# A change to a kernel

A Trainium2 kernel in raw Bass. Each change is traced through the code before it is run; then its result is given, and at the end why.

## The inputs

From the reference program:

~~~python
D_MODEL = 1024
BATCH = 1
SEQ = 1024
DEPTH = 2
DEC_BATCH = 8
DEC_SEQ = 4
PAST_LEN = 4096
PAGE_SIZE = 128
EPS = 1e-6
POOL_GROUPS = 4
POOL_GC = 64
POOL_W = POOL_GROUPS * POOL_GC
POOL_WINDOWS = (2, 4, 8, 16)
POOL_BUF = 15
MLA_H = 8
Q_LORA = 256
KV_LORA = 128
NOPE = 64
ROPE_DIM = 32
V_DIM = 64
MLA_W = MLA_H * V_DIM
ROPE_BASE = 10000.0
MLA_SCALE = (NOPE + ROPE_DIM) ** -0.5
Q_BLOCK = 128
GLA_H = 4
GLA_DK = 32
GLA_DV = 64
GLA_W = GLA_H * GLA_DV
GATE_RANK = 16
GATE_TAU = 16.0
GLA_CHUNK = 64
IN_WIDTHS = (POOL_W, Q_LORA, KV_LORA, ROPE_DIM, GLA_H * GLA_DK, GLA_H * GLA_DK, GLA_W, GATE_RANK, GLA_W)
IN_SPLITS = tuple(int(s) for s in np.cumsum(IN_WIDTHS)[:-1])
P_IN = sum(IN_WIDTHS)
MIX_W = POOL_W + MLA_W + GLA_W
N_MEM = 256
X_H = 4
X_HD = 128
X_W = X_H * X_HD
N_GROUPS = 4
EXP_PER_GROUP = 8
N_EXPERTS = N_GROUPS * EXP_PER_GROUP
TOP_K = 2
D_EXPERT = 256
MOE_BLOCK = 128
kernel_name = 'hybrid_pool_mla_gla_hiermoe_step'
~~~

The reference program's inputs, by name, type and shape:

~~~text
x_prompt: float32 [1, 1024, 1024]
x_sample: float32 [8, 4, 1024]
mem_prompt: float32 [1, 256, 1024]
cache_ckv: float32 [2, 320, 128, 128]
cache_kpe: float32 [2, 320, 128, 32]
page_table: int32 [8, 32]
state_pool: float32 [2, 8, 15, 256]
state_gla: float32 [2, 8, 4, 32, 64]
cache_mem_k: float32 [2, 8, 256, 4, 128]
cache_mem_v: float32 [2, 8, 256, 4, 128]
g_mix: float32 [2, 1024]
w_in: float32 [2, 1024, 1456]
w_pool: float32 [2, 4, 64, 64]
pool_scale: float32 [2, 256]
g_qn: float32 [2, 256]
w_uq: float32 [2, 256, 768]
g_kvn: float32 [2, 128]
w_uk: float32 [2, 128, 8, 64]
w_uv: float32 [2, 128, 8, 64]
w_gk2: float32 [2, 16, 128]
b_gk: float32 [2, 128]
g_gla: float32 [2, 64]
w_out: float32 [2, 1024, 1024]
g_x: float32 [2, 1024]
g_mem: float32 [2, 1024]
w_xq: float32 [2, 1024, 512]
w_xk: float32 [2, 1024, 512]
w_xv: float32 [2, 1024, 512]
w_xo: float32 [2, 512, 1024]
g_ffn: float32 [2, 1024]
w_rg: float32 [2, 1024, 4]
b_rg: float32 [2, 4]
w_re: float32 [2, 1024, 32]
b_re: float32 [2, 32]
w_eg: float32 [2, 32, 1024, 256]
w_eu: float32 [2, 32, 1024, 256]
w_ed: float32 [2, 32, 256, 1024]
g_final: float32 [1024]
~~~

## The kernel

This version passes the check below. Parts that the changes do not touch are left out, as marked.

~~~python
from contextlib import ExitStack
import numpy as np
import concourse.bass as bass
from concourse import mybir
F32 = mybir.dt.float32
I32 = mybir.dt.int32
U8 = mybir.dt.uint8
ALU = mybir.AluOpType
ACT = mybir.ActivationFunctionType
AX = mybir.AxisListType.X
P = 128
DEPTH, D, SEQ, DB, DT = 2, 1024, 1024, 8, 4
KT = D // P
ND = DB * DT
TOK = SEQ + ND
# ... lines 16 to 18 left out
EPS = 1e-6
H, NOPE, ROPE, VD = 8, 64, 32, 64
QK = NOPE + ROPE
MLA_SCALE = float(QK) ** -0.5
# ... lines 23 to 28 left out
PAST = PAGES * PAGE
KROW = 32
BLK = PAST // P
XH, XHD, NMEM = 4, 128, 256
X_SCALE = float(XHD) ** -0.5
NG, EPG, NE, DE = 4, 8, 32, 256
CAP = 128
OVER = 16
NBLK = NE + OVER
WE = KT * 2 * DE + DE // P * D
NR = NG + NE
# ... lines 40 to 46 stand in the diff
IN_MT, OUT_MT, XK_MT, XQ_MT, XO_MT = 8, 8, 4, 4, 8
RING = 4
RING_USES = IN_MT + OUT_MT + XK_MT + XQ_MT + XO_MT // 2
_c = {}
# ... lines 51 to 57 stand in the diff
_v = {}
_at = 0
for _n, _w in (("g_mix", 8), ("g_x", 8), ("g_ffn", 8), ("g_mem", 8), ("g_qn", 2), ("g_kvn", 1), ("b_gk", 1),
# ... lines 61 to 64 left out
def constants():
    c = np.zeros((P, NCONST), np.float32)
    def put(name, a):
        at, w = _c[name]
        c[:, at:at + w] = np.asarray(a, np.float32).reshape(-1, w) if np.ndim(a) == 2 else a
    i = np.arange(P)
    put("ident", np.eye(P))
    put("ones", 1.0)
    put("causal", np.where(i[None, :] <= i[:, None], 0.0, NEG))
# ... lines 74 to 83 stand in the diff
    put("colbatch", np.broadcast_to(col.reshape(1, -1), (P, DB * ND)))
    w = np.array([[WINDOWS[2 * k + p // 64] for k in range(2)] for p in range(P)], np.float32)
    put("pool_inv", 1.0 / w)
    n = np.arange(1, 17, dtype=np.float32)[None, None, :]
    put("pool_fix", (w[:, :, None] / np.minimum(n, w[:, :, None])).reshape(P, -1))
    put("iota32", np.broadcast_to(np.arange(NE)[None, :] - NE, (P, NE)))
# ... lines 90 to 95 stand in the diff
    ang = (pos[None, :] * inv[:, None].astype(np.float32)).astype(np.float32)
    cos, sin = np.cos(ang), np.sin(ang)
    rope = np.stack([np.concatenate([cos, cos]), np.concatenate([-sin, sin])], 1).astype(np.float32)
    s, t = np.arange(P)[:, None], np.arange(P)[None, :]
    masks = [((s // (2 * z) == t // (2 * z)) & (s % (2 * z) < z) & (t % (2 * z) >= z)) for z in LEVELS]
    return c, rope, np.stack(masks, 1).astype(np.float32)
def build(nc, ins, outs):
    with ExitStack() as ctx:
# ... lines 104 to 106 left out
        def sem(name):
            s = ctx.enter_context(nc.semaphore(name))
            sems.append(s)
            return s
# ... lines 111 to 116 left out
        W = KT * TOK
        pages, page_i, page_f = sb("pages", [P, DB], I32), sb("page_i", [P, DB], I32), sb("page_f", [P, DB])
        nmax = sb("nmax", [P, 2, 2])
# ... lines 120 to 123 left out
        ps = ctx.enter_context(nc.psum_tensor("ps", [P, 8, 512], F32))
        def view(at, *shape):
            n = int(np.prod(shape))
            v = arena[:, at:at + n]
            names = [f"a{k}" for k in range(len(shape))]
            if len(shape) == 1:
                return v
            return v.rearrange(f"p ({' '.join(names)}) -> p {' '.join(names)}",
                               **{n_: s for n_, s in zip(names[1:], shape[1:])})
        MIX, XN, PR, VG = 0, W, 2 * W, 3 * W
        SC = 3 * W + (NT + 1) * 512
        def con(name, rows=P):
            at, w = _c[name]
            return consts[0:rows, at:at + w]
# ... lines 138 to 140 left out
        ident, ones = con("ident"), con("ones")
        mix = view(MIX, KT, TOK)
# ... lines 143 to 153 left out
        dsum = view(MIX + 7 * TOK + 304, 2, 2, DB, POOL_BUF + DT)
        wpool = view(SC, 2, P)
        wgk = view(MIX + 4928, P)
        q_h = view(XN, 2, TOK)
# ... lines 158 to 164 stand in the diff
        qswap = view(S2, TOK)
        pt = view(S2 + TOK, 2, 512)
        w_h = view(S2 + TOK + 1024, 2, 384)
# ... lines 168 to 171 left out
        ckv_new, kr_new, ckv_tok = view(keep, ND), view(keep + 32, ND), view(keep + 64, P)
# ... lines 173 to 185 left out
        g_eb, g_ek = ([view(S2 + at + k, P) for at in (256, 2336)] for k in (0, P))
        g_qe, g_kt, g_ktt = view(S2 + 512, 2, P), view(S2 + 768, 2, P), view(S2 + 1024, 2, P)
        g_o, g_sq, g_tmp = view(S2 + 1280, 2, GW), view(S2 + 1792, GW), view(S2 + 2048, GW)
        g_last, g_ms = view(S2 + 2304, 2, DB), view(S2 + 2320, 2, GH)
# ... lines 190 to 199 stand in the diff
        mem_r, mv = view(SC + 6144, NMEM), view(MIX + 7 * TOK, 2, 512)
        qt, xon = view(XN, 2, XH, P), view(XN + 1024, 2, XH, XHD)
        kd, vd = view(XN + 2048, 2, XH, NMEM), view(XN + 4096, 2, 2, 512)
        d_qm = view(XN + 6144, XH, DB, ND)
# ... lines 204 to 211 left out
        e_all, oh1, oh2, both, r_tmp, rank = (view(R + 324 + 288 * k, NT + 1, NE) for k in range(6))
# ... lines 213 to 236 left out
        act_step, dve_step, pool_step = sem("act_step"), sem("dve_step"), sem("pool_step")
# ... lines 238 to 252 left out
        at_done, at_free, g_spread = sem("at_done"), sem("at_free"), sem("g_spread")
        kt_done, kt_evac, st_done, st_ready = sem("kt_done"), sem("kt_evac"), sem("st_done"), sem("st_ready")
# ... lines 255 to 263 stand in the diff
        mstd_ready, mnorm_ready, mv_done, mv_evac = sem("mstd_ready"), sem("mnorm_ready"), sem("mv_done"), sem("mv_evac")
        qt_ready = sem("qt_ready")
# ... lines 266 to 285 left out
            def mark(self, ins):
                self.n += 1
                return ins.then_inc(self.sem, 1)
            def sync(self):
                self.eng.wait_ge(self.sem, self.n)
# ... lines 291 to 430 left out
        def _(pe):
            pe.wait_ge(setup, 80)
            with pe.Fori(0, DEPTH) as l:
# ... lines 434 to 509 left out
                def proj(q, k, b):
                    bank = 4 + b
# ... lines 512 to 545 left out
                with pe.Fori(0, H // 2) as i:
                    for p in range(2):
# ... lines 548 to 563 left out
                        def values(qb, used):
                            for g, s in enumerate(used):
                                pe.wait_ge(tp_free[s % 2], n9 + s // 2 + 1)
                                for kb in range(4 * g, min(4 * g + 4, qb + 1)):
                                    if qb % 4 == 0 and kb == 0:
                                        pe.wait_ge(y_free, 4 * i + 2 * p + qb // 4 + 1)
                                    mm = pe.matmul(ps[:, 6 + qb // 4, (qb % 4) * P:(qb % 4 + 1) * P], v_h[:, p, kb, :],
                                                   pt[:, s % 2, (kb - 4 * g) * P:(kb - 4 * g + 1) * P],
                                                   start=kb == 0, stop=kb == qb)
                            if qb % 4 == 3:
                                mm.then_inc(y_done, 1)
# ... lines 575 to 594 left out
                pe.sem_inc(at_done, 1)
                pe.sem_inc(o_done, 1)
                def levels(p, first, w, idx):
                    for j, lv in enumerate(idx):
                        pe.wait_ge(at_free, first + j + 1)
# ... lines 600 to 603 left out
                def tile(i, p):
# ... lines 605 to 614 left out
                    pe.transpose(ps[:, 7, 0:P], g_kt[:, p, :], ident).then_inc(kt_done, 1)
# ... lines 616 to 637 left out
                pe.transpose(ps[0:ND, 7, 0:P], g_kt[:, 0, 0:ND], ident).then_inc(kt_done, 1)
# ... lines 639 to 653 left out
                pe.wait_ge(o_norm, NT + 2)
                pe.wait_ge(ot_evac, NT + 2)
                for k in range(2):
# ... lines 657 to 724 stand in the diff
                stage_end(pe, 4)
                linear(1, IN_MT, 2, mix)
# ... lines 727 to 916 left out
        def _(act):
            step = Steps(act, act_step)
            act.wait_ge(setup, 80)
            with act.Fori(0, DEPTH) as l:
# ... lines 921 to 927 left out
                def roots(src, r, width, count, base, ready, done):
                    for c in range(count):
                        act.wait_ge(ready, base + c + 1)
                        act.activation(r[:, c * width:(c + 1) * width], src[:, c, 0:width], ACT.Sqrt,
                                       bias=EPS).then_inc(done, 1)
# ... lines 933 to 947 left out
                act.activation(rstd[:, 1, :].rearrange("p (c n) -> p c n", c=NCH), ps[:, NCH:2 * NCH, 0:CH], ACT.Sqrt,
                               bias=EPS).then_inc(lat_std, 1)
# ... lines 950 to 952 left out
                for t in range(NT + 1):
# ... lines 954 to 959 left out
                    if t == 2:
                        act.wait_ge(z_done, 1)
                        act.wait_ge(kr_ready, 1)
                        act.activation(la.rearrange("p (c n) -> p c n", c=NCH), ps[:, 0:NCH, 0:CH], ACT.Identity,
                                       bias=gain("b_gk")).then_inc(z_evac, 1)
# ... lines 965 to 1016 left out
                act.wait_ge(w_full[0], 16 * (H // 2 + 1))
                act.wait_ge(w_full[1], 16 * (H // 2 + 1))
                act.sem_inc(o_evac, 2)
                act.sem_inc(ot_evac, 1)
                def exps(n, p, w, lv):
# ... lines 1022 to 1026 left out
                    if w == P:
                        step.mark(act.activation(g_ek[p], g_b[:, p, :], ACT.Exp, scale=-1.0, bias=g_b[:, p, P - 1:P]))
                        act.activation(g_last[:, p, 0:1], g_b[:, p, P - 1:P], ACT.Exp).then_inc(g_exp, 1)
                    else:
                        step.mark(act.activation(g_ek[0][:, 0:w], g_ek[0][:, 0:w], ACT.Exp))
                        act.activation(g_last[:, 0, :], g_b[:, 0, 0:ND].rearrange("p (b t) -> p b t", b=DB)[:, :, DT - 1], ACT.Exp).then_inc(g_exp, 1)
                def take_kt(n, p, w):
                    act.wait_ge(kt_done, n)
                    act.activation(g_ktt[0:w, p, :], ps[0:w, 7, 0:P], ACT.Copy).then_inc(kt_evac, 1)
                def take_o(n, p, w):
                    act.wait_ge(o_done, n + 1)
                    act.activation(g_o[0:w, p, :], ps[0:w, 4 + p, 0:GW], ACT.Copy).then_inc(o_evac, 1)
                    act.wait_ge(o_sum, n)
                    act.activation(g_ms[0:w, 1, :], g_ms[0:w, 0, :], ACT.Sqrt, bias=EPS, scale=1.0 / GV).then_inc(o_root, 1)
                def take_ot(n, w, cols):
                    act.wait_ge(ot_done, n)
                    act.activation(mix[:, 6:8, cols], ps[:, 6, 0:2 * w].rearrange("p (k t) -> p k t", k=2), ACT.Copy,
                                   scale=gain("g_gla")).then_inc(ot_evac, 1)
# ... lines 1045 to 1048 left out
                act.activation(g_last[:, 0, 0:1], g_b[:, 0, P - 1:P], ACT.Exp).then_inc(g_exp, 1)
# ... lines 1050 to 1067 left out
                for h in range(GH):
                    rows, cols = slice(GK * h, GK * (h + 1)), slice(GV * h, GV * (h + 1))
                    act.dma_start(outs["gla_p"][bass.ds(l, 1), h].rearrange("a k v -> (a k) v"), state[rows, cols]).then_inc(states_stored, 16)
                    act.dma_start(outs["gla_s"][bass.ds(l, 1), :, h].rearrange("a b k v -> (a k) b v"), d_state[rows, :, cols]).then_inc(states_stored, 16)
                act.wait_ge(states_stored, 16 * (DB + 4 + 2 * GH))
# ... lines 1073 to 1093 stand in the diff
                stage_end(act, 4)
                act.wait_ge(mem_full, 16)
                act.activation(mem_sq, mem, ACT.Square, scale=D ** -0.5).then_inc(msq_ready, 1)
                for k in range(KT):
                    if k == RING:
                        act.wait_ge(mssq_ready, 1)
                        act.activation(mem_r, ps[:, 6, 0:NMEM], ACT.Sqrt, bias=EPS).then_inc(mstd_ready, 1)
# ... lines 1101 to 1103 left out
                for j in range(XK_MT):
                    act.wait_ge(lin_done, IN_MT + OUT_MT + j + 1)
                    act.activation(mk[:, j, :], ps[:, (j % 2) * NCH, 0:NMEM], ACT.Copy).then_inc(lin_evac, 1)
                for t in range(2):
                    act.wait_ge(mv_done, t + 1)
                    act.activation(mv[:, t, :], ps[:, 6 + t, :], ACT.Copy).then_inc(mv_evac, 1)
# ... lines 1110 to 1114 left out
                def x_exps(n, p, w):
                    act.wait_ge(xm_ready, n)
                    for h in range(XH):
                        last = act.activation(px[0:w, p, h, :], ps[0:w, 2 * p + h // 2, (h % 2) * NMEM:(h % 2 + 1) * NMEM], ACT.Exp,
                                              bias=xm[0:w, p, 4 + h:5 + h], scale=X_SCALE, accum_out=xm[0:w, p, 8 + h:9 + h])
                    last.then_inc(xp_ready, 1)
                def keep_pt(n, p):
                    for g in range(2):
                        act.wait_ge(xt_done, 2 * n + g + 1)
                        act.activation(pxt[:, p, g, :], ps[:, 4 + g, :], ACT.Copy).then_inc(xt_evac, 1)
# ... lines 1125 to 1140 left out
                for c, tok in chunks:
                    act.wait_ge(lg_done, c + 1)
                    act.activation(lgt[0:NR, tok], ps[0:NR, c, 0:CH], ACT.Identity, bias=gain("b_r", 0, NR)).then_inc(lg_evac, 1)
                def keep_rows(t):
# ... lines 1145 to 1149 left out
                    act.activation(xr[0:m, t % 4, :].rearrange("p (a n) -> p a n", a=2), ps[0:m, b:b + 2, :], ACT.Copy).then_inc(xr_evac, 1)
# ... lines 1151 to 1153 left out
                act.activation(r_exp, r_exp, ACT.Exp).then_inc(rx_out, 1)
# ... lines 1155 to 1157 left out
                def gate_exp(n):
                    act.wait_ge(gu_done, n + 1)
                    act.activation(h_e, ps[:, 2, 0:DE], ACT.Exp, scale=-1.0).then_inc(ge_ready, 1)
                def keep_h(n, p):
                    act.wait_ge(ht_done, n + 1)
                    act.activation(h_t[:, p].rearrange("p k t -> p (k t)"), ps[:, 6, 0:DE], ACT.Copy).then_inc(ht_evac, 1)
# ... lines 1164 to 1212 left out
        def _(dve):
# ... lines 1214 to 1217 left out
            with dve.Fori(0, DEPTH) as l:
# ... lines 1219 to 1274 left out
                dve.tensor_tensor(kr[64:96, :], kr[64:96, :], kswap[64:96, :], ALU.add).then_inc(kr_ready, 1)
                dve.wait_ge(lat_std, 1)
                step(dve.reciprocal(rstd[:, 0, :], rstd[:, 0, :]))
                dve.reciprocal(rstd[:, 1, :], rstd[:, 1, :]).then_inc(lat_norm, 1)
# ... lines 1279 to 1303 left out
                dve.sem_inc(y_free, 2)
# ... lines 1305 to 1307 left out
                def max_of(qb, item):
# ... lines 1309 to 1311 left out
                    dve.tensor_scalar(nmax[:, qb % 2, 1:2], nmax[:, qb % 2, 0:1], -MLA_SCALE, None, ALU.mult).then_inc(nmax_ready, 1)
                def piece(p, k, b, tp, h):
                    dve.wait_ge(tp_done, tp)
                    if k < 3:
                        tok = (slice(0, 512), slice(512, 1024), slice(SEQ, TOK))[k]
                        src, dst = ps[0:QK, 4 + b, 0:tok.stop - tok.start], q_h[0:QK, p, tok]
                        dve.tensor_copy(dst, src).then_inc(tp_free[b], 1)
                    elif k < 5:
                        tok = (slice(0, 512), slice(512, 1024))[k - 3]
# ... lines 1321 to 1327 stand in the diff
                    src = q_h[64:96, p, SEQ:TOK].rearrange("p (b t) -> p b t", b=DB)
                    for j in range(4):
                        step.mark(dve.tensor_copy(qpe_dec[32 * j:32 * j + 32, :, j, bass.ds(DT * h, DT)], src))
                    step.mark(dve.tensor_copy(qpe_new[64:96, :, bass.ds(DT * h, DT)], src))
# ... lines 1332 to 1380 left out
                def take_levels(n8, p, w, order):
                    for j, lv in enumerate(order):
                        dve.wait_ge(at_done, n8 + j + 1 + 1)
                        src = ps[0:w, j % 4, 0:GH * w].rearrange("p (h t) -> p h t", h=GH)
                        dst = g_att[0:w, p, :, 0:w]
# ... lines 1386 to 1391 left out
                def norm_o(n, p, w, gate):
                    dve.wait_ge(o_evac, n + 2)
                    step(dve.tensor_tensor(g_sq[0:w, :], g_o[0:w, p, :], g_o[0:w, p, :], ALU.mult))
                    dve.tensor_reduce(g_ms[0:w, 0, :], g_sq[0:w, :].rearrange("p (h v) -> p h v", h=GH), AX, ALU.add).then_inc(o_sum, 1)
# ... lines 1396 to 1413 left out
                with dve.Fori(0, NT // 2) as i:
                    for p in range(2):
# ... lines 1416 to 1420 left out
                        for j, lv in enumerate([NL - 1] + list(range(NL - 1))):
                            dve.wait_ge(at_done, taken + j + 1 + 1)
                            dve.sem_inc(turn, 1)
# ... lines 1424 to 1430 left out
                            dve.sem_inc(turn, 1)
# ... lines 1432 to 1437 left out
                        dve.scalar_tensor_tensor(out=state, in0=state, scalar=g_last[:, p, 0:1], in1=g_tmp,
                                                 op0=ALU.mult, op1=ALU.add).then_inc(st_ready, 1)
# ... lines 1440 to 1464 left out
                dve.tensor_tensor(d_kt[0:ND], g_ktt[0:ND, 0, :].unsqueeze(1).broadcast_to([ND, DB, P]),
                                  con("rowbatch", ND).unsqueeze(2).broadcast_to([ND, DB, P]), ALU.mult).then_inc(dkt_ready, 1)
                norm_o(NT + 1, 0, ND, vg[0:ND, NT, GW:512])
                for b in range(DB):
# ... lines 1469 to 1471 left out
                    dve.scalar_tensor_tensor(out=d_state[:, b, :], in0=d_state[:, b, :], scalar=g_last[:, 0, b:b + 1], in1=g_tmp,
                                             op0=ALU.mult, op1=ALU.add).then_inc(st_ready, 1)
# ... lines 1474 to 1533 stand in the diff
                def add_linear(tiles, first, at=0):
                    for j in range(tiles):
                        dve.wait_ge(lin_done, first + j + 1)
                        xs = x[:, at + j, :].rearrange("p (c n) -> p c n", c=NCH)
                        dve.tensor_tensor(xs, xs, ps[:, (j % 2) * NCH:(j % 2 + 1) * NCH, 0:CH], ALU.add).then_inc(lin_evac, 1)
# ... lines 1539 to 1563 left out
                def x_norm(n, p, w):
                    dve.wait_ge(xv_done, n)
                    step.sync()
                    dve.tensor_tensor(xon[0:w, p], ps[0:w, 6, :].rearrange("p (h v) -> p h v", h=XH),
                                      xm[0:w, p, 12:16].unsqueeze(2).broadcast_to([w, XH, XHD]), ALU.mult).then_inc(xon_ready, 1)
                def x_keep(n, w, dst):
                    dve.wait_ge(xot_done, n)
                    dve.tensor_copy(dst, ps[:, 7, 0:XH * w].rearrange("p (h t) -> p h t", h=XH)).then_inc(xot_evac, 1)
# ... lines 1572 to 1618 left out
                    step(dve.tensor_tensor(tmp, onehot, every(con("iota32")[:, 0:n]), ALU.mult))
# ... lines 1620 to 1653 left out
                step.mark(dve.tensor_scalar(base, con("iota32"), float(CAP), float(CAP * NE), ALU.mult, ALU.add))
                step(dve.tensor_tensor(jump, oend, nov, ALU.subtract))
                step(dve.tensor_tensor(jump, jump, con("iota32"), ALU.subtract))
# ... lines 1657 to 1727 left out
        def _(pool):
# ... lines 1729 to 1732 left out
            step(pool.tensor_tensor(page_f[:, :], page_f[:, :], con("pmod").broadcast_to([P, DB]), ALU.add))
# ... lines 1734 to 1736 left out
            pool.dma_start(slots.rearrange("(p n) (f c) -> p (n f) c", p=P, c=512),
                           zeros.unsqueeze(1).broadcast_to([P, NBLK * CAP // P * 2, 512])).then_inc(slots_clear, 16)
            with pool.Fori(0, DEPTH) as l:
# ... lines 1740 to 1746 left out
                def rope_q(p, n):
# ... lines 1748 to 1751 left out
                    pool.tensor_tensor(q_h[64:96, p, :], q_h[64:96, p, :], qswap[64:96, :], ALU.add).then_inc(q_rope, 1)
# ... lines 1753 to 1764 left out
                pool.sem_inc(g_pool, 1)
                scale_mask = con("headmask").unsqueeze(2).broadcast_to([P, GH, P])
                def prepare(n, p, cols):
                    q, k = pr[:, 6, cols], pr[:, 7, cols]
                    pool.tensor_tensor(g_q0[:, p], q.unsqueeze(1).broadcast_to([P, GH, P]), scale_mask, ALU.mult).then_inc(g_spread, 1)
# ... lines 1770 to 1789 left out
                pool.memset(d_state, 0.0).then_inc(ds_clear, 1)
                stage_end(pool, 3)
# ... lines 1792 to 1804 stand in the diff
                stage_end(pool, 5)
                stage_end(pool, 6)
# ... lines 1807 to 1818 left out
                pool.sem_inc(qt_ready, 1)
# ... lines 1820 to 1832 left out
                pool.sem_inc(rows_ready, 1)
# ... lines 1834 to 1848 left out
def layout(i):
# ... lines 1850 to 1852 left out
    def tiles(w, m=P):
# ... lines 1854 to 1858 left out
    at = np.cumsum([0, 256, 256, 128, ROPE, 128, 128, GW, 16, GW])
# ... lines 1860 to 1881 left out
    def put(name, a):
        at, n = _v[name]
        a = np.broadcast_to(a.reshape(-1, a.shape[-1]), (L, a.shape[-1]))
        v[:, :, at:at + n] = a.reshape(L, n, P).transpose(0, 2, 1)
# ... lines 1886 to 1925 left out
    return tuple(np.ascontiguousarray(a) for a in got)
~~~

## The check

Each version is built for the chip and then run in the instruction-level simulator with its race detector on. The run must end, and the outputs must be finite and agree with the reference within bounds. A version can fail by a data race, a semaphore race, a deadlock, NaN or inf, wrong values, a read of memory that it has not written, or a refusal by the build. The simulator fills memory that was never written with NaN and refuses most reads of bytes that still belong to an earlier tile. The race detector takes semaphore waits and drains, with what follows from them, as order. Queue order serves between TensorE's matmuls and transposes, except in the row-tile case below; on another engine it does not order a compute instruction's write after an earlier compute instruction's read, whatever the distance. It also counts as data races, when nothing orders them, two engines on one PSUM bank and 32-partition quadrant, reads included; two matmuls from different row tiles of one tiling mode into one bank and quadrant; and two Pool instructions in which different Q7 cores both read or both write the same 16 partitions, the cores being counted from each operand's start partition. A wait on an engine's compute instruction covers its earlier compute instructions. Most reads of SBUF or PSUM bytes last written under another tensor's name are refused, padding included.

## Change 1, to the kernel above

~~~diff
--- before.py
+++ after.py
@@ -40,7 +40,7 @@
 NEG = -1e30
 SCRATCH = 6640
 DSPLIT = 5
-NSLOT, NGR = 4, BLK // 4
+NSLOT = 3
 NPHYS = 320
 NXQ = (NT + 1) * P
 LOG_SCALE = float(np.log(GK ** -0.5))
@@ -51,7 +51,7 @@
 _at = 0
 for _n, _w in (("ident", 128), ("ones", 128), ("causal", 128), ("below", 128), ("headmask", GH), ("bdmask", GW),
                ("newmask", DB * ND), ("rowbatch", DB), ("colbatch", DB * ND), ("pool_inv", 2), ("pool_fix", 32),
-               ("iota32", 32), ("steps128", 8), ("pmod", 1), ("over", OVER)):
+               ("iota32", 32), ("steps128", 8), ("pmod", 1), ("over", OVER), ("sel", ND)):
     _c[_n] = (_at, _w)
     _at += _w
 NCONST = _at
@@ -74,10 +74,10 @@
     put("below", (i[:, None] < i[None, :]).astype(np.float32))
     put("headmask", (i[:, None] // GK == np.arange(GH)[None, :]) * np.float32(GK ** -0.5))
     put("bdmask", (i[:, None] // GK == np.arange(GW)[None, :] // GV).astype(np.float32))
-    key = np.arange(P)[:, None, None]
+    key = np.arange(ND)[None, None, :]
     b = np.arange(DB)[None, :, None]
-    t = (np.arange(ND) % DT)[None, None, :]
-    ok = (key // DT == b) & (key % DT <= t) & (key < ND)
+    t = (np.arange(P) % DT)[:, None, None]
+    ok = (key // DT == b) & (key % DT <= t)
     put("newmask", np.where(ok, 0.0, NEG).reshape(P, -1))
     put("rowbatch", (i[:, None] // DT == np.arange(DB)[None, :]).astype(np.float32))
     col = (np.arange(ND)[None, :] // DT == np.arange(DB)[:, None]).astype(np.float32)
@@ -90,6 +90,7 @@
     put("steps128", np.broadcast_to(128.0 * np.arange(1, 9)[None, :], (P, 8)))
     put("pmod", (i % (P // PAGES))[:, None])
     put("over", np.broadcast_to(np.arange(OVER)[None, :], (P, OVER)))
+    put("sel", (i[:, None] % ND == np.arange(ND)[None, :]).astype(np.float32))
     pos = np.concatenate([np.arange(SEQ), PAST + np.arange(ND) % DT]).astype(np.float32)
     half = ROPE // 2
     inv = np.float32(10000.0) ** (-np.arange(half, dtype=np.float32) * np.float32(2.0) / np.float32(ROPE))
@@ -158,7 +159,7 @@
         k_h = view(XN + 2 * TOK, 2, TOK)
         v_h = view(XN + 4 * TOK, 2, NT, P)
         prob = view(XN + 4 * TOK + 2048, 2, SEQ)
-        q_dec = view(SC, DB, 224)
+        q_dec = view(SC, DB, ND)
         qpe_dec = view(SC + 1792, DB, 4, ND)
         qpe_new = view(SC + 2816, DB, ND)
         S2 = SC + 3072
@@ -190,10 +191,16 @@
         d_state, d_qe, d_kt = view(XN + 3584, DB, GW), view(XN + 5632, DB, ND), view(XN + 5888, DB, P)
         ck = [view(XN + j * 5120, BLK, P) for j in range(NSLOT)]
         kr_c = [view(XN + j * 5120 + 4096, BLK, ROPE) for j in range(NSLOT)]
-        ct, k4 = view(S2, 2, 512), view(S2 + 1024, 2, P)
-        pd = view(S2 + 1280, BLK, ND)
-        mx, diag, mb, sm, p_new = (view(S2 + 2304 + 32 * k, ND) for k in range(5))
-        small, d_o, o_lat = nmax[:, 0, :], view(S2 + 2464, P), view(S2 + 2592, H, DB, DT)
+        HB = BLK // 2
+        ct, k4 = view(XN + NSLOT * 5120, 2, HB, P), view(XN + NSLOT * 5120 + 4096, 2, 512)
+        pd, pdt = view(XN + NSLOT * 5120 + 5120, 2 * 512), view(S2, 2, 512)
+        o_part, o_lat = view(S2 + 1024, DB, P), view(S2 + 2048, H, DB, DT)
+        p_new, w_sel = view(S2 + 2304, DB, ND), view(S2 + 2560, DB, ND)
+        ckv_rep, pn_t, pn_w = view(SC + 256, 4, ND), view(SC + 384, 2, ND), view(SC + 448, DB, ND)
+        m_all, l_all, m_neg = (view(SC + 704 + DB * k, DB) for k in range(3))
+        m_new, l_new = view(SC + 728, DB), view(SC + 736, DB)
+        st_t, st_d, st_e = view(SC + 744, 2, 5, ND), view(SC + 1064, 5, ND), view(SC + 1224, 5, ND)
+        st_m, st_r = view(SC + 1384, ND), view(SC + 1416, ND)
         mem, mem_n, mem_sq = view(VG, KT, NMEM), view(VG + 2048, KT, NMEM), view(SC + 4096, KT, NMEM)
         wxv = view(SC, KT, 512)
         xq, mk = view(MIX, XH, TOK), view(MIX + XH * NXQ, XH, NMEM)
@@ -255,9 +262,9 @@
         o_done, o_evac, o_sum, o_root, o_norm = sem("o_done"), sem("o_evac"), sem("o_sum"), sem("o_root"), sem("o_norm")
         ot_done, ot_evac, ds_full = sem("ot_done"), sem("ot_evac"), sem("ds_full")
         ds_clear, dkt_ready = sem("ds_clear"), sem("dkt_ready")
-        tok_done, tok_evac = sem("tok_done"), sem("tok_evac")
-        ct_done, ct_evac, k4_done, k4_evac = sem("ct_done"), sem("ct_evac"), sem("k4_done"), sem("k4_evac")
-        sc_done, shifted, pd_ready = sem("sc_done"), sem("shifted"), sem("pd_ready")
+        turned, k4_done, k4_evac = sem("turned"), sem("k4_done"), sem("k4_evac")
+        turn_free = [sem("turn_free_act"), sem("turn_free_dve")]
+        sc_done, m_ready, pd_ready, pv_done, o_kept = sem("sc_done"), sem("m_ready"), sem("pd_ready"), sem("pv_done"), sem("o_kept")
         tail_pe, tail_dve = sem("tail_pe"), sem("tail_dve")
         ck_full = [sem(f"ck_full{j}") for j in range(NSLOT)]
         mem_full, wxv_full, msq_ready, mssq_ready = sem("mem_full"), sem("wxv_full"), sem("msq_ready"), sem("mssq_ready")
@@ -657,68 +664,109 @@
                     mm = pe.transpose(ps[:, 6, k * ND:(k + 1) * ND], g_o[0:ND, 0, k * P:(k + 1) * P], ident[0:ND, 0:ND])
                 mm.then_inc(ot_done, 1)
                 stage_end(pe, 3)
-                pe.transpose(ps[0:ND, 3, 0:P], ckv_new, ident).then_inc(tok_done, 1)
-                pe.wait_ge(tok_evac, 1)
-                def turn_over(n, g):
+                pe.wait_ge(tail_dve, 1)
+                pe.transpose(ps[:, 3, 0:P], ckv_rep.rearrange("p r k -> p (r k)"), ident).then_inc(tail_pe, 1)
+                for n in range(DB):
+                    out = ps[0:ND, 7, n * ND:(n + 1) * ND]
+                    pe.matmul(out, q_dec[:, n, :], ckv_new, start=True, stop=False)
+                    mm = pe.matmul(out, qpe_new[64:96, n, :], kr_new[64:96, :], start=False, stop=True)
+                mm.then_inc(tail_pe, 1)
+                def ring_turns(u, blocks):
+                    if u >= 2:
+                        pe.wait_ge(turn_free[u % 2], u // 2)
+                    for j, b in enumerate(blocks):
+                        mm = pe.transpose(ps[:, u % 2, j * P:(j + 1) * P], b, ident)
+                    mm.then_inc(turned, 1)
+                def turn_half(n, h, u):
                     s = n % NSLOT
-                    if g == 0:
-                        pe.wait_ge(ck_full[s], 32 * (n // NSLOT + 1))
-                    pe.wait_ge(ct_evac, NGR * n + g + 1)
+                    for g in range(4):
+                        ring_turns(u + g, [ck[s][:, HB * h + 4 * g + j, :] for j in range(4)])
+                    if 2 * n + h >= 1:
+                        pe.wait_ge(k4_evac, 2 * n + h)
+                    for g in range(4):
+                        mm = pe.transpose(ps[:, 2, g * P:(g + 1) * P],
+                                          kr_c[s][:, HB * h + 4 * g:HB * h + 4 * g + 4, :].rearrange("p j r -> p (j r)"), ident)
+                    mm.then_inc(k4_done, 1)
+                def turn_probs(n, u):
+                    pe.wait_ge(pd_ready, n + 2)
+                    for g in range(2):
+                        ring_turns(u + g, [pd[:, (4 * g + j) * P:(4 * g + j + 1) * P] for j in range(4)])
+                def latent_scores(n, h, first):
+                    bank = 4 + 2 * (n % 2) + h
                     for j in range(4):
-                        mm = pe.transpose(ps[:, g % 2, j * P:(j + 1) * P], ck[s][:, 4 * g + j, :], ident)
-                    mm.then_inc(ct_done, 1)
-                    pe.wait_ge(k4_evac, NGR * n + g + 1)
-                    pe.transpose(ps[:, 2, 0:P], kr_c[s][:, 4 * g:4 * g + 4, :].rearrange("p j r -> p (j r)"), ident).then_inc(k4_done, 1)
-                def block_scores(n, g):
-                    out = ps[:, 4 + 2 * (n % 2) + g // 4, (g % 4) * P:(g % 4 + 1) * P]
-                    pe.wait_ge(ct_evac, NGR * n + g + 3)
-                    pe.wait_ge(k4_evac, NGR * n + g + 2)
-                    pe.matmul(out, k4[:, g % 2, :], qpe_dec[:, n, :, :].rearrange("p j q -> p (j q)"), start=True, stop=False)
-                    for j in range(4):
-                        mm = pe.matmul(out, ct[:, g % 2, j * P:(j + 1) * P], q_dec[:, n, 96 - ND * j:224 - ND * j],
-                                       start=False, stop=j == 3)
-                    mm.then_inc(sc_done, 1)
-                def new_scores(n):
-                    if n:
-                        pe.wait_ge(tail_dve, 5 * n)
-                    pe.matmul(ps[0:ND, 3, 0:ND], ckv_new, q_dec[:, n, 96:128], start=True, stop=False)
-                    pe.matmul(ps[0:ND, 3, 0:ND], kr_new[64:96, :], qpe_new[64:96, n, :], start=False, stop=True).then_inc(tail_pe, 1)
-                def max_rows(n):
-                    pe.wait_ge(tail_dve, 5 * n + 1)
-                    pe.transpose(ps[0:ND, 3, 0:P], mx, ident).then_inc(tail_pe, 1)
-                def max_everywhere(n):
-                    pe.wait_ge(tail_dve, 5 * n + 2)
-                    pe.matmul(ps[:, 3, 0:ND], ones[0:ND, :], diag[0:ND, :], start=True, stop=True).then_inc(tail_pe, 1)
-                def latents(n):
-                    pe.wait_ge(tail_dve, 5 * n + 3)
-                    for j in range(BLK):
-                        pe.matmul(ps[0:ND, 3, 0:P], pd[:, j, :], ck[n % NSLOT][:, j, :], start=j == 0, stop=False)
-                    pe.matmul(ps[0:ND, 3, 0:P], p_new[0:ND, :], ckv_tok[0:ND, :], start=False, stop=True)
-                    pe.matmul(ps[0:ND, 3, P:P + 1], sm, ones[:, 0:1], start=True, stop=True).then_inc(tail_pe, 1)
-                def latents_back(n):
-                    pe.wait_ge(tail_dve, 5 * n + 4)
-                    pe.transpose(ps[:, 3, 0:ND], d_o[0:ND, :], ident[0:ND, 0:ND]).then_inc(tail_pe, 1)
+                        mm = pe.matmul(ps[ND * j:ND * (j + 1), bank, :].rearrange("p (g k) -> p g k", g=4), q_dec[:, n, :],
+                                       ct[:, h].rearrange("p (g j) k -> p g j k", j=4)[:, :, j, :],
+                                       start=first, stop=not first, skip_group_check=True)
+                    return mm
+                def rope_scores(n, h, first):
+                    return pe.matmul(ps[:, 4 + 2 * (n % 2) + h, :], qpe_dec[:, n, :, :].rearrange("p j q -> p (j q)"), k4[:, h, :],
+                                     start=first, stop=not first, skip_group_check=True)
+                def half_ready(n, h, u):
+                    pe.wait_ge(turn_free[0], (u + 4) // 2)
+                    pe.wait_ge(turn_free[1], (u + 4) // 2)
+                    pe.wait_ge(k4_evac, 2 * n + h + 1)
+                def values(n, u):
+                    pe.wait_ge(turn_free[0], (u + 2) // 2)
+                    pe.wait_ge(turn_free[1], (u + 2) // 2)
+                    if n >= 1:
+                        pe.wait_ge(o_kept, n)
+                    for g in range(8):
+                        for j in range(4):
+                            mm = pe.matmul(ps[ND * j:ND * (j + 1), 3, 0:P],
+                                           pdt[:, g // 4, (g % 4) * P + ND * j:(g % 4) * P + ND * (j + 1)],
+                                           ck[n % NSLOT][:, 4 * g + j, :], start=g == 0, stop=g == 7, skip_group_check=True)
+                    mm.then_inc(pv_done, 1)
+                u = 0
                 for n in range(DB):
-                    turn_over(n, 0)
-                    for g in range(NGR):
-                        if g + 1 < NGR:
-                            turn_over(n, g + 1)
-                        block_scores(n, g)
-                        if n >= 1:
-                            if g == 0:
-                                max_rows(n - 1)
-                            if g == 1:
-                                max_everywhere(n - 1)
-                            if g == 3:
-                                latents(n - 1)
-                            if g == 5:
-                                latents_back(n - 1)
-                    new_scores(n)
-                for f in (max_rows, max_everywhere, latents, latents_back):
-                    f(DB - 1)
-                pe.wait_ge(tail_dve, 5 * DB)
+                    pe.wait_ge(ck_full[n % NSLOT], 32 * (n // NSLOT + 1))
+                    u0 = u
+                    turn_half(n, 0, u0)
+                    u = u0 + 4
+                    if n >= 1:
+                        up = u
+                        turn_probs(n - 1, up)
+                        u += 2
+                    u1 = u
+                    turn_half(n, 1, u1)
+                    u = u1 + 4
+                    half_ready(n, 0, u0)
+                    rope_scores(n, 0, True)
+                    latent_scores(n, 0, False)
+                    if n == 1:
+                        pe.wait_ge(tail_dve, 3)
+                    if n >= 1:
+                        values(n - 1, up)
+                    half_ready(n, 1, u1)
+                    latent_scores(n, 1, True)
+                    rope_scores(n, 1, False).then_inc(sc_done, 1)
+                pe.wait_ge(pd_ready, DB + 1)
+                pe.wait_ge(tail_dve, 4)
+                pe.wait_ge(k4_evac, 2 * DB)
+                pe.transpose(ps[0:DB, 2, 0:P], m_all, ident)
+                pe.transpose(ps[0:DB, 2, P:P + ND], m_new[0:ND, :], ident[0:ND, 0:ND])
+                pe.transpose(ps[0:DB, 2, 160:160 + P], l_all, ident)
+                pe.transpose(ps[0:DB, 2, 160 + P:320], l_new[0:ND, :], ident[0:ND, 0:ND]).then_inc(tail_pe, 1)
+                turn_probs(DB - 1, u)
+                values(DB - 1, u)
+                pe.wait_ge(tail_dve, 6)
+                pe.transpose(ps[:, 2, 0:DB], st_e[0:DB, 0:4, :].rearrange("p j q -> p (j q)"), ident[0:DB, 0:DB])
+                pe.transpose(ps[0:ND, 2, DB:2 * DB], st_e[0:DB, 4, :], ident[0:DB, 0:DB]).then_inc(tail_pe, 1)
+                pe.wait_ge(tail_dve, 7)
+                for g in range(2):
+                    mm = pe.transpose(ps[:, 2, 64 + g * ND:64 + (g + 1) * ND], pn_w[0:ND, 4 * g:4 * g + 4, :].rearrange("p b k -> p (b k)"),
+                                      ident[0:ND, 0:ND])
+                mm.then_inc(tail_pe, 1)
+                pe.wait_ge(tail_dve, 8)
+                pe.wait_ge(o_kept, DB)
+                for n in range(DB):
+                    r = slice(ND * (n % 4), ND * (n % 4) + ND)
+                    out = ps[:, 4, n * ND:(n + 1) * ND]
+                    pe.matmul(out, o_part[:, n, :], w_sel[:, n, :], start=True, stop=False)
+                    mm = pe.matmul(out, ckv_tok[r, :], pn_t[r, n // 4, :], start=False, stop=True)
+                mm.then_inc(tail_pe, 1)
+                pe.wait_ge(tail_dve, 9)
                 for h in range(H):
-                    mm = pe.matmul(ps[64 * (h % 2):64 * (h % 2) + 64, 0, (h // 2) * ND:(h // 2 + 1) * ND],
+                    mm = pe.matmul(ps[64 * (h % 2):64 * (h % 2) + 64, 5, (h // 2) * ND:(h // 2 + 1) * ND],
                                    wuv[:, h * VD:(h + 1) * VD], o_lat[:, h].rearrange("p b t -> p (b t)"),
                                    start=True, stop=True, skip_group_check=True)
                 mm.then_inc(tail_pe, 1)
@@ -1073,21 +1121,34 @@
                 step.sync()
                 step.restart()
                 stage_end(act, 3)
-                act.sem_inc(ct_evac, 2)
-                for n in range(DB + 1):
-                    for g in range(NGR if n < DB else 0):
-                        act.wait_ge(ct_done, NGR * n + g + 1)
-                        act.activation(ct[:, g % 2, :], ps[:, g % 2, :], ACT.Copy).then_inc(ct_evac, 1)
-                        if n >= 1 and g == 3:
-                            act.wait_ge(shifted, n)
-                            step.mark(act.activation(pd, pd, ACT.Exp, scale=MLA_SCALE))
-                            act.activation(p_new[0:ND, :], p_new[0:ND, :], ACT.Exp, scale=MLA_SCALE).then_inc(pd_ready, 1)
-                    if n == DB:
-                        act.wait_ge(shifted, n)
-                        step.mark(act.activation(pd, pd, ACT.Exp, scale=MLA_SCALE))
-                        act.activation(p_new[0:ND, :], p_new[0:ND, :], ACT.Exp, scale=MLA_SCALE).then_inc(pd_ready, 1)
-                act.wait_ge(tail_pe, 5 * DB + 1)
-                act.activation(mix[:, 2:6, SEQ:TOK], ps[:, 0, 0:4 * ND].rearrange("p (k t) -> p k t", k=4), ACT.Copy).then_inc(act_step, 1)
+                def take_turn(u, dst):
+                    act.wait_ge(turned, u + 1)
+                    act.activation(dst, ps[:, 0, :], ACT.Copy).then_inc(turn_free[0], 1)
+                def probs(n):
+                    act.wait_ge(m_ready, n + 1)
+                    act.activation(pd, ps[:, 4 + 2 * (n % 2):6 + 2 * (n % 2), :].rearrange("p a n -> p (a n)"), ACT.Exp,
+                                   bias=m_neg[:, n:n + 1], scale=MLA_SCALE, accum_out=l_all[:, n:n + 1]).then_inc(pd_ready, 1)
+                act.wait_ge(tail_dve, 3)
+                act.activation(p_new[0:ND], p_new[0:ND], ACT.Exp, scale=MLA_SCALE).then_inc(pd_ready, 1)
+                u = 0
+                for n in range(DB):
+                    for h in range(2):
+                        take_turn(u, ct[:, h, 0:4, :].rearrange("p b k -> p (b k)"))
+                        if h == 0 and n >= 1:
+                            probs(n - 1)
+                        take_turn(u + 2, ct[:, h, 8:12, :].rearrange("p b k -> p (b k)"))
+                        u += 4
+                        if h == 0 and n >= 1:
+                            take_turn(u, pdt[:, 0, :])
+                            u += 2
+                    act.wait_ge(k4_done, 2 * n + 2)
+                    act.activation(k4[:, 1, :], ps[:, 2, :], ACT.Copy).then_inc(k4_evac, 1)
+                probs(DB - 1)
+                take_turn(u, pdt[:, 0, :])
+                act.wait_ge(tail_dve, 5)
+                act.activation(st_e[0:DB], st_d[0:DB], ACT.Exp, scale=MLA_SCALE).then_inc(pd_ready, 1)
+                act.wait_ge(tail_pe, 7)
+                act.activation(mix[:, 2:6, SEQ:TOK], ps[:, 5, 0:4 * ND].rearrange("p (k t) -> p k t", k=4), ACT.Copy).then_inc(act_step, 1)
                 step.n += 1
                 step.sync()
                 step.restart()
@@ -1321,7 +1382,7 @@
                         dve.tensor_copy(k_h[0:NOPE, p, tok], ps[0:NOPE, 4 + b, :]).then_inc(tp_free[b], 1)
                     else:
                         dve.wait_ge(zeroed, 1)
-                        dve.tensor_copy(q_dec[:, :, bass.ds(96 + DT * h, DT)],
+                        dve.tensor_copy(q_dec[:, :, bass.ds(DT * h, DT)],
                                         ps[:, 4 + b, 0:ND].rearrange("p (b t) -> p b t", b=DB)).then_inc(tp_free[b], 1)
                 def q_pe(p, n, h):
                     dve.wait_ge(q_rope, n)
@@ -1474,60 +1535,70 @@
                 step.sync()
                 step.restart()
                 stage_end(dve, 3)
-                dve.sem_inc(k4_evac, 1)
-                dve.wait_ge(tok_done, 1)
-                dve.tensor_copy(ckv_tok[0:ND, :], ps[0:ND, 3, 0:P]).then_inc(tok_evac, 1)
-                def take_k4(n, g):
-                    dve.wait_ge(k4_done, NGR * n + g + 1)
-                    dve.tensor_copy(k4[:, g % 2, :], ps[:, 2, 0:P]).then_inc(k4_evac, 1)
-                def blocks_of(n):
-                    return ps[:, 4 + 2 * (n % 2):6 + 2 * (n % 2), :].rearrange("p a n -> p (a n)").rearrange("p (j q) -> p q j", q=ND)
+                dve.tensor_copy(ckv_rep, ckv_new.unsqueeze(1).broadcast_to([P, 4, ND])).then_inc(tail_dve, 1)
+                dve.wait_ge(tail_pe, 1)
+                dve.tensor_copy(ckv_tok, ps[:, 3, 0:P]).then_inc(tail_dve, 1)
+                dve.wait_ge(tail_pe, 2)
+                step(dve.tensor_tensor(p_new[0:ND], ps[0:ND, 7, 0:DB * ND].rearrange("p (b k) -> p b k", b=DB),
+                                       con("newmask", ND).rearrange("p (b k) -> p b k", b=DB), ALU.add))
+                step(dve.tensor_reduce(m_new[0:ND, :], p_new[0:ND], AX, ALU.max))
+                dve.tensor_tensor(p_new[0:ND], p_new[0:ND], m_new[0:ND, :].unsqueeze(2).broadcast_to([ND, DB, ND]),
+                                  ALU.subtract).then_inc(tail_dve, 1)
+                def take_turn(u, dst):
+                    dve.wait_ge(turned, u + 1)
+                    dve.tensor_copy(dst, ps[:, 1, :]).then_inc(turn_free[1], 1)
                 def maxima(n):
-                    dve.wait_ge(sc_done, NGR * (n + 1))
-                    dve.wait_ge(tail_pe, 5 * n + 1)
-                    step.mark(dve.tensor_tensor(p_new[0:ND, :], ps[0:ND, 3, 0:ND],
-                                                con("newmask", ND).rearrange("p (b q) -> p b q", b=DB)[:, n, :], ALU.add))
-                    step(dve.tensor_reduce(mx, blocks_of(n), AX, ALU.max))
-                    dve.tensor_tensor(mx[0:ND, :], mx[0:ND, :], p_new[0:ND, :], ALU.max).then_inc(tail_dve, 1)
-                def diagonal(n):
-                    dve.wait_ge(tail_pe, 5 * n + 2)
-                    step(dve.reduce_max(small[0:ND, 0:1], ps[0:ND, 3, 0:P], AX))
-                    dve.tensor_scalar(diag[0:ND, :], ident[0:ND, 0:ND], small[0:ND, 0:1], None, ALU.mult).then_inc(tail_dve, 1)
-                def shift(n):
-                    dve.wait_ge(tail_pe, 5 * n + 3)
-                    step(dve.tensor_copy(mb, ps[:, 3, 0:ND]))
-                    step.mark(dve.tensor_tensor(p_new[0:ND, :], p_new[0:ND, :], mb[0:ND, :], ALU.subtract))
-                    dve.tensor_tensor(pd.rearrange("p j q -> p q j"), blocks_of(n), mb.unsqueeze(2).broadcast_to([P, ND, BLK]),
-                                      ALU.subtract).then_inc(shifted, 1)
-                def sums(n):
-                    dve.wait_ge(pd_ready, n + 1)
-                    step(dve.tensor_reduce(sm, pd.rearrange("p j q -> p q j"), AX, ALU.add))
-                    dve.tensor_tensor(sm[0:ND, :], sm[0:ND, :], p_new[0:ND, :], ALU.add).then_inc(tail_dve, 1)
-                def normalise(n):
-                    dve.wait_ge(tail_pe, 5 * n + 4)
-                    step(dve.reciprocal(small[0:ND, 1:2], ps[0:ND, 3, P:P + 1]))
-                    dve.tensor_scalar(d_o[0:ND, :], ps[0:ND, 3, 0:P], small[0:ND, 1:2], None, ALU.mult).then_inc(tail_dve, 1)
-                def keep_latent(n):
-                    dve.wait_ge(tail_pe, 5 * n + 5)
-                    dve.tensor_copy(o_lat[:, :, n, :], ps[:, 3, 0:ND].rearrange("p (h t) -> p h t", h=H)).then_inc(tail_dve, 1)
-                    dve.wait_ge(tail_dve, 5 * n + 5)
+                    dve.wait_ge(sc_done, n + 1)
+                    step(dve.reduce_max(m_all[:, n:n + 1], ps[:, 4 + 2 * (n % 2):6 + 2 * (n % 2), :].rearrange("p a n -> p (a n)"), AX))
+                    dve.tensor_scalar(m_neg[:, n:n + 1], m_all[:, n:n + 1], -MLA_SCALE, None, ALU.mult).then_inc(m_ready, 1)
+                def keep_o(n):
+                    dve.wait_ge(pv_done, n + 1)
+                    dve.tensor_copy(o_part[:, n, :], ps[:, 3, 0:P]).then_inc(o_kept, 1)
+                u = 0
                 for n in range(DB):
-                    for g in range(NGR):
-                        take_k4(n, g)
-                        if n >= 1:
-                            if g == 1:
-                                diagonal(n - 1)
-                            if g == 2:
-                                shift(n - 1)
-                            if g == 3:
-                                sums(n - 1)
-                            if g == 5:
-                                normalise(n - 1)
-                            if g == 6:
-                                keep_latent(n - 1)
-                    maxima(n)
-                for f in (diagonal, shift, sums, normalise, keep_latent):
-                    f(DB - 1)
+                    if n >= 1:
+                        maxima(n - 1)
+                    for h in range(2):
+                        take_turn(u + 1, ct[:, h, 4:8, :].rearrange("p b k -> p (b k)"))
+                        take_turn(u + 3, ct[:, h, 12:16, :].rearrange("p b k -> p (b k)"))
+                        u += 4
+                        if h == 0:
+                            dve.wait_ge(k4_done, 2 * n + 1)
+                            dve.tensor_copy(k4[:, 0, :], ps[:, 2, :]).then_inc(k4_evac, 1)
+                            if n >= 1:
+                                take_turn(u + 1, pdt[:, 1, :])
+                                u += 2
+                    if n >= 1:
+                        keep_o(n - 1)
+                dve.wait_ge(pd_ready, 1)
+                step.mark(dve.tensor_reduce(l_new[0:ND, :], p_new[0:ND], AX, ALU.add))
+                maxima(DB - 1)
+                step.sync()
+                dve.sem_inc(tail_dve, 1)
+                dve.wait_ge(tail_pe, 3)
+                step(dve.tensor_copy(st_t[0:DB].rearrange("p a j q -> p (a j q)"), ps[0:DB, 2, 0:320]))
+                step(dve.tensor_reduce(st_m[0:DB, :], st_t[0:DB, 0].rearrange("p j q -> p q j"), AX, ALU.max))
+                dve.tensor_tensor(st_d[0:DB], st_t[0:DB, 0], st_m[0:DB, :].unsqueeze(1).broadcast_to([DB, 5, ND]),
+                                  ALU.subtract).then_inc(tail_dve, 1)
+                take_turn(u + 1, pdt[:, 1, :])
+                dve.wait_ge(pd_ready, DB + 2)
+                step(dve.tensor_tensor(st_d[0:DB], st_e[0:DB], st_t[0:DB, 1], ALU.mult))
+                step(dve.tensor_reduce(st_r[0:DB, :], st_d[0:DB].rearrange("p j q -> p q j"), AX, ALU.add))
+                step(dve.reciprocal(st_r[0:DB, :], st_r[0:DB, :]))
+                dve.tensor_tensor(st_e[0:DB], st_e[0:DB], st_r[0:DB, :].unsqueeze(1).broadcast_to([DB, 5, ND]),
+                                  ALU.mult).then_inc(tail_dve, 1)
+                keep_o(DB - 1)
+                dve.wait_ge(tail_pe, 4)
+                step.mark(dve.tensor_tensor(w_sel, con("sel").unsqueeze(1).broadcast_to([P, DB, ND]),
+                                            ps[:, 2, 0:DB].unsqueeze(2).broadcast_to([P, DB, ND]), ALU.mult))
+                dve.tensor_tensor(pn_w[0:ND], p_new[0:ND], ps[0:ND, 2, DB:2 * DB].unsqueeze(2).broadcast_to([ND, DB, ND]),
+                                  ALU.mult).then_inc(tail_dve, 1)
+                dve.wait_ge(tail_pe, 5)
+                step.sync()
+                dve.tensor_copy(pn_t, ps[:, 2, 64:64 + 2 * ND].rearrange("p (g q) -> p g q", g=2)).then_inc(tail_dve, 1)
+                dve.wait_ge(tail_pe, 6)
+                dve.tensor_copy(o_lat, ps[:, 4, 0:DB * ND].rearrange("p (b h t) -> p h b t", b=DB, h=H)).then_inc(tail_dve, 1)
+                dve.wait_ge(tail_dve, 9)
                 step.sync()
                 step.restart()
                 stage_end(dve, 4)
@@ -1792,13 +1863,13 @@
                 step(pool.tensor_copy(page_i[:, :], page_f[:, :]))
                 for n in range(DB):
                     if n >= NSLOT:
-                        pool.wait_ge(tail_pe, 5 * (n - NSLOT) + 4)
+                        pool.wait_ge(pv_done, n - NSLOT + 1)
                     for dst, cache in ((ck[n % NSLOT], "cache_ckv"), (kr_c[n % NSLOT], "cache_kpe")):
                         pool.indirect_dma_start(dst.rearrange("p j c -> p (j c)"), None,
                                                 ins[cache].rearrange("l n (q k) c -> (l n q) (k c)", k=KROW),
                                                 bass.IndirectOffsetOnAxis(ap=page_i[:, n:n + 1], axis=0)).then_inc(ck_full[n % NSLOT], 16)
                 for j in range(NSLOT):
-                    pool.wait_ge(ck_full[j], 32 * (DB // NSLOT))
+                    pool.wait_ge(ck_full[j], 32 * ((DB - 1 - j) // NSLOT + 1))
                 step(pool.tensor_scalar(page_f[:, :], page_f[:, :], float(NPHYS * PAGE // KROW), None, ALU.add))
                 step.restart()
                 stage_end(pool, 4)
~~~

### Trace

1. Hunks in order.
- `NSLOT` 4→3, `NGR` dropped; constant `sel` added; `newmask` becomes [query, batch, key].
- `q_dec` shrinks to [DB, 32]; the DVE copy offset drops the 96.
- New views `ct`, `k4`, `pd` (behind the slots), `pdt`, `o_part`, `o_lat`, `p_new`, `w_sel` (S2), and small buffers in SC+256..1448.
- Semaphores `turned`, `turn_free[2]`, `m_ready`, `pv_done`, `o_kept` come in; `tok_*`, `ct_*`, `shifted` go out.
- PE decode rewritten: banks 0/1 ring, 2 rope keys and statistics, 3 values, 4–7 scores, 4 merge, 5 output.
- ACT and DVE rewritten to match; Pool gates gathers on `pv_done`.

2. Space. W = 8·1056 = 8448. The scores over 1024 tokens give NT = 8, so SC = XN + 16896 + 4608 = XN+21504. `pd` ends at XN+15360+5120+1024 = XN+21504, exactly SC, so it does not overlap `q_dec`. `w_sel` ends at S2+2816, below the old S2+2848. `st_r` ends at SC+1448, below `qpe_dec` at SC+1792. The zeroing behind `zeroed` and the placement of `wuv` are left out.

3. Ring of banks 0/1. n=0: u0=0, u1=4. n=1: u0=8, up=12, u1=14. Each later batch adds 10, and the tail uses u=78. All bases are even, so ACT (u, u+2) reads only bank 0 and DVE (u+1, u+3) only bank 1. Turn 14 waits `turn_free[0] >= 7`, which is the copies of turns 0,2,…,12. `half_ready(1,0,8)` wants 6 on both (turns to 10 and 11). `values(0,12)` wants 7 on both (turns 12 and 13). The counts agree.

4. Can a copy overwrite `ct`, `k4` or `pdt` under a PE read? Each copy waits on `turned` or `k4_done` from a PE instruction issued after the previous batch's scores and after `values(n-2)`. Such a wait covers the earlier PE instructions. For `pd`, `probs(n)` waits on `m_ready`, which follows `sc_done n+1`, which follows `turn_probs(n-1)` on PE. All four rewrites are ordered.

5. `k4_evac` now has two incrementers. DVE gives 2n+1 after `k4_done 2n+1`. ACT gives 2n+2 after `k4_done 2n+2`, which PE raises only past `wait_ge(k4_evac, 2n+1)`. The increments alternate strictly, and bank 2 has one engine at a time.

6. Score banks. Batch 2 rewrites banks 4/5 after `turn_probs(1)` waited `pd_ready >= 3`. That is `probs(1)`, which covers `probs(0)` and through it `maxima(0)`. Bank 7 holds the new-token scores and bank 3 the `ckv_rep` transpose. At n=1, `pe.wait_ge(tail_dve, 3)` stands before `values(0)` and before the bank 7 scores. Later `values(n)` waits `o_kept n`.

7. Written-bits. For h=0 the rope matmul starts all four quadrants and the latent matmuls add. For h=1 each latent matmul starts its own quadrant j. The Trainium skill, "PSUM — Partial Sum Buffer", limits the clearing to the quadrants written, so the rope matmul adds everywhere. `values` keeps one group per quadrant. Probability block g, sub-block j pairs with `ck[:, 4*g+j]`, matching 16h+4g'+j.

8. Deadlock? `turn_probs(n-1)` needs `probs(n-1)`. That sits on ACT after turn u0 only and needs `maxima(n-1)`, which is first in DVE's trip. `keep_o(n-1)` ends DVE's trip, after the turns that `values` needs. Gather 3 waits `pv_done 1`, raised in PE's trip 1. Slots hold batches {0,3,6}, {1,4,7}, {2,5}, and the final waits are 96, 96, 64. In the tail, `tail_pe` runs 1..7, `tail_dve` 1..9 and `pd_ready` to 10, with each wait behind its producer. No cycle forms.

9. Tail on bank 2. The four transposes fill columns 0:128, 128:160, 160:288 and 288:320 after `pd_ready 9`, `tail_dve 4` and `k4_evac 16`. The next PE writes wait `tail_dve 6` and `7`, which cover DVE's reads. `st_d` is rewritten after `pd_ready 10`, past ACT's read. Each DVE instruction has one PSUM input. `m_new` and `l_new` are written before `tail_dve 4`.

10. Legality of positions. Outputs at partition 96 (j=3) and operands at partition 96 (n%4=3) are new. The Trainium skill, "TensorE: Matmul & The Clock Gate", lists 0/32/64/96 as tile positions. `ckv_tok[r]` and `pn_t[r]` start on the same partition, so the page allows them.

11. Row tiles in the earlier groups. In bank 7 the 32-row matmuls all use rows 64:96, which is one row tile. The 8- and 32-row transposes into bank 2 all start at row 0. `latent_scores` and `values` contract over 128 rows and differ only by column tile. None of these pairs crosses row tiles.

12. The merge loop. `r = slice(ND * (n % 4), ND * (n % 4) + ND)` and `out = ps[:, 4, n * ND:(n + 1) * ND]`. The second matmul is `pe.matmul(out, ckv_tok[r, :], pn_t[r, n // 4, :], start=False, stop=True)`, with K=32 and M=128.
- n=0: rows 0:32, columns 0:32.
- n=1: rows 32:64, columns 32:64.
- n=3: rows 96:128, columns 96:128.
- n=7: rows 96:128, columns 224:256.

All of them write bank 4 on all four quadrants, in the same 32×128 tiling mode. Does anything order n=0's second matmul before n=1's? The loop holds no wait and no drain, and its only increment is `mm.then_inc(tail_pe, 1)` after the last trip. Between the two stands the 128-row `o_part` matmul, related to each by queue order alone. The check withholds queue order across row tiles and counts such a pair as a race. The PSUM page likewise says different row tiles cannot share a bank at once without software synchronisation, and disjoint columns do not help. The Trainium skill does not say that a full-array matmul in between separates them. The pair is unordered.

13. Remaining places. After the merge, `o_lat` is copied behind `tail_pe 6`, and bank 5 is written behind `tail_dve 9`. Bank 5's last readers were `maxima(6)` and `probs(6)`, covered by `pd_ready 9`. `newmask` leaves key 4b open for every query and batch, so `m_new` is finite. `sel` picks rows with p % 32 = q, summing the four weighted partial outputs.

14. Weighing. Semaphore counts, slots, layout and arithmetic close. The one open place is step 12, where matmuls from row tiles 0, 32, 64 and 96 write bank 4 with no wait, and it is met on every schedule in the first layer. A refusal of partition 96 would come earlier, but the skill permits that position. A pass needs the interleaved full-array matmul to count as order. The forecast is a data race on PSUM bank 4 in the merge loop.

Verdict before the run: it fails with a data race (chance of passing: 27 in 100).

### Result

The version failed with a data race.

~~~text
PsumBankConflict: PSUM bank conflict (core 0): PE WRITE(ps) and the earlier PE WRITE(ps) both use PSUM bank 4, partitions 0-31, and nothing orders them: the earlier instruction is PE instruction #2050 and engine PE is only synchronized with PE instructions through #2048. PSUM collision: two Tensor Engine matmuls from different row tiles (stationary operands at SBUF partitions 0 and 32, tiling mode 32x128) write the same PSUM bank quadrant (partitions 0-127 and 0-127) without ordering. The PE array runs different row tiles of one tiling mode concurrently; on trn2 this is NRT error 1004 (PSUM_COLLISION) at 4 or more fp32 columns per matmul and silently wrong sums at 1-2 columns.
Prior Instruction I-2604 :  PE Matmult out=[dt.float32@ps_set+2048:[[4096, 128], [1, 32]]] in=[dt.float32@arena_set+30336:[[36592, 32], [1, 32]], dt.float32@arena_set+36448:[[36592, 32], [1, 128]]] start_tensor_calc=False stop_tensor_calc=True tile_size=(32, 128) tile_position=(0, 0) 
Current Instruction I-2606 :  PE Matmult out=[dt.float32@ps_set+2080:[[4096, 128], [1, 32]]] in=[dt.float32@arena_set+1201280:[[36592, 32], [1, 32]], dt.float32@arena_set+1207392:[[36592, 32], [1, 128]]] start_tensor_calc=False stop_tensor_calc=True tile_size=(32, 128) tile_position=(32, 0) 
~~~

## Trying a fix

Step 12 found this fault. I-2604 and I-2606 are the `ckv_tok[r, :]` matmuls of n=0 and n=1, at `tile_position` (0, 0) and (32, 0), writing bank 4 at +2048 and +2080. Only queue order separates them; each row tile needs its own bank.

~~~diff
--- before.py
+++ after.py
@@ -761,5 +761,5 @@
                 for n in range(DB):
                     r = slice(ND * (n % 4), ND * (n % 4) + ND)
-                    out = ps[:, 4, n * ND:(n + 1) * ND]
+                    out = ps[:, 4 + n % 4, (n // 4) * ND:(n // 4 + 1) * ND]
                     pe.matmul(out, o_part[:, n, :], w_sel[:, n, :], start=True, stop=False)
                     mm = pe.matmul(out, ckv_tok[r, :], pn_t[r, n // 4, :], start=False, stop=True)
@@ -1598,5 +1598,6 @@
                 dve.tensor_copy(pn_t, ps[:, 2, 64:64 + 2 * ND].rearrange("p (g q) -> p g q", g=2)).then_inc(tail_dve, 1)
                 dve.wait_ge(tail_pe, 6)
-                dve.tensor_copy(o_lat, ps[:, 4, 0:DB * ND].rearrange("p (b h t) -> p h b t", b=DB, h=H)).then_inc(tail_dve, 1)
+                step(dve.tensor_copy(o_lat[:, :, 0:4, :], ps[:, 4:8, 0:ND].rearrange("p b (h t) -> p h b t", h=H)))
+                dve.tensor_copy(o_lat[:, :, 4:8, :], ps[:, 4:8, ND:2 * ND].rearrange("p b (h t) -> p h b t", h=H)).then_inc(tail_dve, 1)
                 dve.wait_ge(tail_dve, 9)
                 step.sync()
~~~

Bank 4 + n % 4 now receives 32-row matmuls from row tile n % 4 alone. The last readers of banks 4 to 7 lie behind `pd_ready` 9, and bank 5 is rewritten after `tail_dve` 9, which follows both copies. Counts on `tail_pe` and `tail_dve` stay. The copies keep three free dimensions each. The remaining risk is a later fault, or wrong values, that the stopped run never reached; it looks modest. Chance of passing: 85 in 100.

The patched version passed the check.

The run confirms that the merge no longer races and that the outputs agree, though the patched version was not run on a chip. The patch cures the fault: every row tile has a bank of its own in the merge. "Each row tile needs its own bank" is too strong: a wait between trips for the earlier trip's matmul would also serve, and the check compares bank and quadrant, not the bank alone. The merge now takes banks 4 to 7, and `step(...)` around the first `o_lat` copy was not tested alone.

## Why change 1 failed

The Trainium skill, "PSUM — Partial Sum Buffer", leaves it to software to keep different row tiles out of one bank at once. Before the change, bank 3 took 32-row matmuls from rows 0:32 (`p_new`) and 64:96 (`kr_new`), but `tail_dve` waits stood between them. The page measured error 1004 from 4 columns up, and these matmuls write 32. Whether the `o_part` matmul keeps the pair apart on a chip was not run.

The trace in hindsight. Step 12 decided the failure and holds: it named the pair that the message reports.

The first run settles two doubts. The interleaved 128-row `o_part` matmul does not count as order for the checker, and the build accepted the operands and outputs at partition 96 of step 10.

Step 2 inferred NT = 8 and could not see the zeroing or the placement of `wuv`. The address `arena_set+30336` equals SC+384 (`pn_t`) with SC = 25344 + 4608 = 29952, which confirms that inference. The patched version passed, so no second fault lay behind the first under this check.

To carry over. When matmuls of one tiling mode take their operands from different row tiles, check that no two row tiles write the same PSUM bank and quadrant unless a wait that covers the earlier matmul or an explicit drain stands between them. Disjoint columns and a full-array matmul in between did not satisfy the check.
